# A change to a kernel

A Trainium2 kernel in Tile for eight cores. Each change is traced through the code before it is run; then its result is given, and at the end why.

## The inputs

From the reference program:

~~~python
D_MODEL = 2048
BATCH = 1
SEQ = 256
DEPTH = 2
N_EVEN = (DEPTH + 1) // 2
N_ODD = DEPTH // 2
DN_ALPHA = (2.0 * DEPTH) ** 0.25
DN_BETA = (8.0 * DEPTH) ** -0.25
LN_EPS = 1e-5
CS_BLOCK = 128
POOL_WIDTH = D_MODEL // 2
POOL_WINDOWS = (2, 4, 8, 16)
POOL_GROUPS = len(POOL_WINDOWS)
POOL_GROUP_DIM = POOL_WIDTH // POOL_GROUPS
SB_HEADS = 8
SB_HEAD_DIM = (D_MODEL - POOL_WIDTH) // SB_HEADS
SB_WIDTH = SB_HEADS * SB_HEAD_DIM
SB_BLOCK = 128
EVEN_IN = POOL_WIDTH + 3 * SB_WIDTH
EVEN_MIX = POOL_WIDTH + SB_WIDTH
SGU_WIDTH = D_MODEL
SGU_GROUPS = 8
SGU_GROUP_DIM = SGU_WIDTH // SGU_GROUPS
SGU_CHUNK = 128
ODD_IN = 2 * SGU_WIDTH
FFN_DIM = 5632
N_EXPERTS = 8
TOP_K = 2
EXPERT_DIM = 1408
kernel_name = 'hybrid_pool_stickbreak_sgu_moe_deepnorm'
_first_inputs = setup_float32
_narrow_inputs = setup_float32
~~~

The reference program's inputs, by name, type and shape, before any split over the cores:

~~~text
x: bfloat16 [1, 256, 2048]
even_w_in: bfloat16 [1, 2048, 4096]
even_pool_w: bfloat16 [1, 4, 256, 256]
even_pool_scale: bfloat16 [1, 1024]
even_w_out: bfloat16 [1, 2048, 2048]
even_ln1_g: bfloat16 [1, 2048]
even_ln1_b: bfloat16 [1, 2048]
even_ffn_w_gu: bfloat16 [1, 2048, 11264]
even_ffn_w_down: bfloat16 [1, 5632, 2048]
even_ln2_g: bfloat16 [1, 2048]
even_ln2_b: bfloat16 [1, 2048]
odd_w_in: bfloat16 [1, 2048, 4096]
odd_sgu_ln_g: bfloat16 [1, 2048]
odd_sgu_ln_b: bfloat16 [1, 2048]
odd_sgu_w: bfloat16 [1, 8, 128, 128]
odd_sgu_b: bfloat16 [1, 8, 128]
odd_w_out: bfloat16 [1, 2048, 2048]
odd_ln1_g: bfloat16 [1, 2048]
odd_ln1_b: bfloat16 [1, 2048]
odd_router: bfloat16 [1, 2048, 8]
odd_moe_w_gu: bfloat16 [1, 8, 2048, 2816]
odd_moe_w_down: bfloat16 [1, 8, 1408, 2048]
odd_ln2_g: bfloat16 [1, 2048]
odd_ln2_b: bfloat16 [1, 2048]
~~~

## The kernel

This version passes the check below. Parts that the changes do not touch are left out, as marked.

~~~python
import math
import numpy as np
from concourse import mybir
import concourse.bass as bass
BF = mybir.dt.bfloat16
F32 = mybir.dt.float32
I32 = mybir.dt.int32
ACT = mybir.ActivationFunctionType
ALU = mybir.AluOpType
AX = mybir.AxisListType
G8 = [list(range(8))]
ALPHA = 4.0 ** 0.25
EPS = 1e-5
NEG = -30000.0
A8 = ("core_a", "core_b", "hbm")
def input_shard_spec():
    return {
        "even_pool_w": (None, ("core_a", "core_b"), None, "hbm"),
        "even_pool_scale": (None, A8),
        "odd_sgu_ln_g": (None, A8),
        "odd_sgu_ln_b": (None, A8),
        "odd_sgu_w": (None, A8, None, None),
        "odd_sgu_b": (None, A8, None),
        "odd_moe_w_gu": (None, A8, None, None),
        "odd_moe_w_down": (None, A8, None, None),
    }
# ... lines 27 to 36 left out
    ident = np.eye(128, dtype=np.float32)
# ... lines 38 to 48 left out
    trile = (j <= k).astype(np.float32)
# ... lines 50 to 55 left out
def kernel(tc, ins, outs):
    nc = tc.nc
    V, S, P, T = nc.vector, nc.scalar, nc.gpsimd, nc.tensor
# ... lines 59 to 65 left out
    es = ExitStack()
    cpool = es.enter_context(tc.sbuf_pool(name="const", bufs=1))
    wa = es.enter_context(tc.sbuf_pool(name="wa", bufs=1))
    wb = es.enter_context(tc.sbuf_pool(name="wb", bufs=11))
    ap_ = es.enter_context(tc.sbuf_pool(name="acts", bufs=1))
    pmm = es.enter_context(tc.psum_pool(name="pmm", bufs=2))
    pbig = es.enter_context(tc.psum_pool(name="pbig", bufs=4))
    psm = es.enter_context(tc.psum_pool(name="psm", bufs=2))
    def WA(name, n, off):
        return wa.tile([128, 16, n], BF, name=name, offset=off)
    def WB(name):
        return wb.tile([128, 2048], BF, name=name, tag="wb")
    SYNC, NOSYNC = mybir.DependencyClass.Sync, mybir.DependencyClass.NoSync
    def after(i, j, cls=NOSYNC):
        tc.add_manual_dep(i.ins, j.ins.name, mybir.DependencyInfo(cls, mybir.DependencyReason.DATA), reason="order")
    chain, pend = [], []
    DEPTH = 3
    def wload(us, out, in_, key=None):
        pend.append((us, out, in_, key))
    def emit(ev=None):
        us, out, in_, key = pend.pop(0)
        i = nc.sync.dma_start(out=out() if callable(out) else out, in_=in_)
        if ev is not None:
            after(i, ev, SYNC)
        if len(chain) >= DEPTH:
            after(i, chain[-DEPTH], SYNC)
        if chain:
            after(i, chain[-1])
        chain.append(i)
        return us
    def loads(us, ev=None):
        while us > 0 and pend:
            us -= emit(ev)
            ev = None
    def need(key):
        while any(p[3] == key for p in pend):
            emit()
    x = ins["x"][0]
    cb = cpool.tile([128, 528], BF, name="cb")
    nc.scalar.dma_start(out=cb[:], in_=cb_d[:, :])
    ident, sel, trile, trilt, ones_b = cb[:, 0:128], cb[:, 128:144], cb[:, 144:272], cb[:, 272:400], cb[:, 400:528]
# ... lines 107 to 109 left out
    nc.sync.dma_start(out=xt1[:], in_=x[128:256, :])
    win = ins["even_w_in"][0].rearrange("(c p) f -> p c f", p=128)
    wqk = []
    for i in range(4):
# ... lines 114 to 118 left out
    cf = cpool.tile([128, 1088], F32, name="cf")
# ... lines 120 to 128 left out
    band = cpool.tile([128, 2, 256], BF, name="band")
    nc.sync.dma_start(out=band[:], in_=band_d[bass.ds(pid, 1)].rearrange("a p h t -> (a p) h t"))
    poolw = cpool.tile([128, 2, 128], BF, name="poolw")
    nc.sync.dma_start(out=poolw[:], in_=ins["even_pool_w"][0, 0].rearrange("(j p) d -> p j d", p=128))
    vrow = cpool.tile([128, 128], BF, name="vrow")
    prow = cpool.tile([16, 128], BF, name="prow")
    lnk = ("even_ln1", "even_ln2", "odd_ln1", "odd_ln2")
    for q, k in enumerate(lnk):
        for e, sfx in enumerate("gb"):
            nc.sync.dma_start(out=vrow[(2 * q + e) * 16:(2 * q + e + 1) * 16, :], in_=ins[f"{k}_{sfx}"][0].rearrange("(c p) -> c p", p=128))
    nc.sync.dma_start(out=prow[0:1, :], in_=ins["even_pool_scale"][0:1, :])
    brows = ap_.tile([16, 2048], BF, name="brows", tag="brz")
    wo = [WB("wo0"), WB("wo1")]
    nc.sync.dma_start(out=wo[0][:], in_=ins["even_w_out"][0, bass.ds(pid * 128, 128), :])
    nc.sync.dma_start(out=wo[1][:], in_=ins["even_w_out"][0, bass.ds(pid * 128 + 1024, 128), :])
    xo = WB("xo")
    for h in range(2):
        nc.sync.dma_start(out=xo[h * 16:(h + 1) * 16, :], in_=x[bass.ds(pid * 16 + h * 128, 16), :])
    gusrc = ins["even_ffn_w_gu"][0].rearrange("(c p) f -> p c f", p=128)
    fgu = []
    for g in range(2):
        t = WA(f"fgu{g}", 704, g * 22528)
        for c in range(0, 16, 4):
            for u in range(2):
                wload(1.09, t[:, c:c + 4, u * 352:(u + 1) * 352], gusrc[:, c:c + 4, bass.ds(pid * 704 + u * 5632 + g * 352, 352)])
        fgu.append(t)
    FJ = [(g, o, m) for g in range(2) for o, m in ((0, 128), (128, 128), (256, 96))]
    fd = [None] * 6
    lazy = {}
    def lz(key, mk, idx):
        def f():
            if key not in lazy:
                lazy[key] = mk()
            return idx(lazy[key])
        return f
    for j, (g, o, m) in enumerate(FJ):
        wload(1.59, lz(f"fd{j}", lambda j=j: WB(f"fd{j}"), lambda t, m=m: t[0:m, :]), ins["even_ffn_w_down"][0, bass.ds(pid * 704 + g * 352 + o, m), :], "fd")
    oh = cpool.tile([128, 8], F32, name="oh")
    wload(.1, oh[:], oh_d[bass.ds(pid, 1)].rearrange("a p e -> (a p) e"), "sm")
    rw = cpool.tile([128, 16, 8], BF, name="rw")
    wload(.9, rw[:], ins["odd_router"][0].rearrange("(c p) e -> p c e", p=128), "sm")
    sg = cpool.tile([128, 256], BF, name="sg")
    sb_ = cpool.tile([128, 256], BF, name="sb_")
    wload(.2, sg[:], ins["odd_sgu_ln_g"][0:1, :].broadcast_to([128, 256]), "sm")
    wload(.2, sb_[:], ins["odd_sgu_ln_b"][0:1, :].broadcast_to([128, 256]), "sm")
    sbs = cpool.tile([128, 128], BF, name="sbs")
    wload(.2, sbs[:], ins["odd_sgu_b"][0, 0:1, :].broadcast_to([128, 128]), "sm")
    sw = cpool.tile([128, 128], BF, name="sw")
    wload(.2, sw[:], ins["odd_sgu_w"][0, 0], "sm")
    wload(.2, brows[:], ins["odd_ln1_b"][0:1, :].broadcast_to([16, 2048]), "sm")
    osrc = ins["odd_w_in"][0].rearrange("(c p) f -> p c f", p=128)
    for i in range(4):
        for u in range(2):
            wload(.8, lz(f"wodd{i}", lambda i=i: WB(f"wodd{i}"), lambda t, u=u: t[:].rearrange("p (c f) -> p c f", c=4)[:, :, u * 256:(u + 1) * 256]),
                  osrc[:, 4 * i:4 * i + 4, bass.ds(pid * 256 + u * 2048, 256)], "odd")
    for j in range(2):
        wload(1.59, lz(f"wodo{j}", lambda j=j: WB(f"wodo{j}"), lambda t: t[:]), ins["odd_w_out"][0, bass.ds(pid * 256 + j * 128, 128), :], "odd")
    MG = [(0, 256, 45056, 53248), (256, 256, 61440, 69632), (512, 256, 0, 8192), (1024, 384, 77824, 32768), (768, 256, 16384, 24576)]
    msrc = ins["odd_moe_w_gu"][0, 0].rearrange("(c p) f -> p c f", p=128)
    for f0, n, o0, o1 in MG:
        for c in range(0, 16, 4):
            for u in range(2):
                wload(.8 * n / 256, lz(f"mgu{f0}_{u}", lambda f0=f0, n=n, u=u, o=(o0, o1)[u]: WA(f"mgu{f0}_{u}", n, o), lambda t, c=c: t[:, c:c + 4, :]),
                      msrc[:, c:c + 4, u * 1408 + f0:u * 1408 + f0 + n], f"mgu{f0}")
    MJ = [(f0, f0 // 128 + k, k) for f0, n, _, _ in MG for k in range(n // 128)]
    for j in range(11):
        wload(1.59, lz(f"md{j}", lambda j=j: WB(f"md{j}"), lambda t: t[:]), ins["odd_moe_w_down"][0, 0, j * 128:(j + 1) * 128, :], "md")
    loads(6.5)
    flip = [0]
    def evac(out, in_):
        flip[0] ^= 1
        if flip[0]:
            return V.tensor_copy(out=out, in_=in_)
        return S.activation(out, in_, ACT.Copy)
    epst = cpool.tile([128, 1], F32, name="epst")
    V.memset(epst[:], EPS)
    nhalf = cpool.tile([128, 1], F32, name="nhalf")
    V.memset(nhalf[:], -0.5)
    one_c = cpool.tile([128, 1], F32, name="one_c")
    V.memset(one_c[:], 1.0)
    one1 = cpool.tile([1, 1], F32, name="one1")
    V.memset(one1[:], 1.0)
    LNEXP, SILU, GELU = "natural_log_exp_and_others", "silu_and_others", "gelu_apprx_tanh_and_others"
    def preload(name, prev=None, sync=None):
        i = S.preload_act_table_set(name)
        if prev is not None:
            after(i, prev)
        if sync is not None:
            after(i, sync, SYNC)
        return i
    def exchange(h, dst, src, **kw):
        with tc.collective(replica_groups=G8, shared_outs=[dst], sems=1, stream=f"s{h}") as cc:
            cc.remote_dma_broadcast_einops(dst, src, remote_sem=cc.sems[0], **kw)
            cc.wait_inc(cc.sems[0], 16, acquire=[dst])
    def rs(h, part, recv):
        exchange(h, recv, part, rearrange="R (S a) f -> S (R a) f", sizes={"a": 16})
    def ag(h, dst, src):
        exchange(h, dst, src, repeat="R p f -> S p R f")
    def bc_tok(ap):
        return ap.unsqueeze(1).broadcast_to([128, 16, 16])
    def bc_ch(ap):
        return ap.unsqueeze(2).broadcast_to([128, 16, 16])
    def bc2(ap, n):
        return ap.unsqueeze(1).broadcast_to([128, 16, n])
    def stats(xr, sq, nm, n):
        st = ap_.tile([128, 2 * n], F32, name=f"st{nm}", tag=f"st{nm[1:]}")
        V.tensor_reduce(out=st[:, 0:n], in_=xr.rearrange("p c a -> p a c"), axis=AX.X, op=ALU.add)
        V.tensor_reduce(out=st[:, n:2 * n], in_=sq.rearrange("p c a -> p a c"), axis=AX.X, op=ALU.add)
        return st
    def colstats(st, xr, nm, n, dep=None):
        pst = psm.tile([128, n + 4], F32, name=f"pst{nm}", tag="sm")
# ... lines 240 to 242 left out
        k = ap_.tile([32, 8], F32, name=f"ks{nm}", tag=f"ks{nm[1:]}")
        V.tensor_copy(out=k[0:n, 0:3], in_=pst[0:n, n:n + 3])
        V.scalar_tensor_tensor(out=k[0:n, 3:4], in0=k[0:n, 0:1], scalar=k[0:n, 1:2], in1=epst[0:n, :], op0=ALU.mult, op1=ALU.add)
# ... lines 246 to 252 left out
    class Norm:
        def __init__(self, nm, lk, own_in, own_out):
            self.nm, self.lk, self.own_in, self.own = nm, lk, own_in, own_out
            self.hall = [None, None]
            self.gk, self.bk = vt[:, 32 * lk:32 * lk + 16], vt[:, 32 * lk + 16:32 * lk + 32]
        def front(self, h, recv):
            nm = f"{self.nm}{h}"
            xr = ap_.tile([128, 16, 16], F32, name=f"xr{nm}", tag=f"xr{h}")
            sq = ap_.tile([128, 16, 16], F32, name=f"sq{nm}", tag=f"sq{h}")
            px = psm.tile([128, 16, 16], F32, name=f"px{nm}", tag="sm")
            for c in range(16):
                T.matmul(px[:, c, :], lhsT=recv[:, c * 128:(c + 1) * 128], rhs=sel, start=True, stop=True)
            V.scalar_tensor_tensor(out=xr[:], in0=self.own_in[:, h], scalar=ALPHA, in1=px[:], op0=ALU.mult, op1=ALU.add)
            S.activation(sq[:], xr[:], ACT.Square)
            return xr, stats(xr[:], sq[:], nm, 16)
        def replicate(self, h, rc):
            dg = ap_.tile([16, 16], F32, name=f"dg{self.nm}{h}", tag=f"dg{h}")
            V.tensor_scalar(out=dg[:], in0=id32[0:16, 0:16], scalar1=rc, scalar2=None, op0=ALU.mult)
            pr = psm.tile([128, 16], F32, name=f"pr{self.nm}{h}", tag="sm")
            T.matmul(pr[:], lhsT=ones[0:16, :], rhs=dg[:], start=True, stop=True)
            return pr
        def dmajor(self, h, recv, quota, dep=None):
            nm = self.nm
            xr, st = self.front(h, recv)
            yield
            k, rc, ve = colstats(st, xr[:], f"{nm}{h}", 16, dep)
            V.tensor_tensor(out=xr[:], in0=xr[:], in1=bc_ch(self.gk), op=ALU.mult)
            yield
            pr = self.replicate(h, rc)
            V.tensor_tensor(out=xr[:], in0=xr[:], in1=bc_tok(pr[:]), op=ALU.mult)
            obf = ap_.tile([128, 16, 16], BF, name=f"obf{nm}{h}", tag=f"obf{h}")
            iob = V.tensor_tensor(out=obf[:], in0=xr[:], in1=bc_ch(self.bk), op=ALU.add)
            hall = ap_.tile([128, 8, 16, 16], BF, name=f"hall{nm}{h}", tag=f"hall{h}")
            ag(h, hall[:].rearrange("p r c a -> p r (c a)"), obf[:].rearrange("p c a -> p (c a)"))
            loads(quota, iob)
            V.tensor_tensor(out=self.own[:, h], in0=xr[:], in1=bc_ch(self.bk), op=ALU.add)
            self.hall[h] = hall
            yield
        def routed(self, h, recv, quota, dep=None):
            nm = self.nm
            xr, st = self.front(h, recv)
            yield
            k, rc, ve = colstats(st, xr[:], f"{nm}{h}", 16, dep)
            xb = ap_.tile([128, 16, 16], BF, name=f"xb{nm}{h}", tag=f"obf{h}")
            V.tensor_tensor(out=xb[:], in0=xr[:], in1=bc_ch(self.gk), op=ALU.mult)
            V.tensor_tensor(out=k[0:16, 6:7], in0=ve, in1=rc, op=ALU.mult)
            dgf = ap_.tile([16, 16], F32, name=f"dgf{h}")
            V.tensor_scalar(out=dgf[:], in0=id32[0:16, 0:16], scalar1=k[0:16, 6:7], scalar2=None, op0=ALU.mult)
            dgb = ap_.tile([16, 16], BF, name=f"dgb{h}")
            V.tensor_copy(out=dgb[:], in_=dgf[:])
            yield
            pl = psm.tile([16, 8], F32, name=f"pl{h}", tag="sm")
            for c in range(16):
                T.matmul(pl[:], lhsT=xb[:, c, :], rhs=rw[:, c, :], start=c == 0, stop=False)
            pf = [pbig.tile([16, 4, 128], F32, name=f"pf{nm}{h}{q}", tag="big") for q in range(4)]
            for q in range(4):
                for c in range(4):
                    T.matmul(pf[q][:, c, :], lhsT=xb[:, 4 * q + c, :], rhs=ident, start=c == 0, stop=False)
            T.matmul(pl[:], lhsT=dgf[:], rhs=bw[:], start=False, stop=True)
            tm = ap_.tile([16, 2064], BF, name=f"tm{nm}{h}", tag=f"part{h}")
            lg = ap_.tile([16, 24], F32, name=f"lg{h}")
            V.tensor_scalar(out=lg[:, 0:8], in0=pl[:], scalar1=rc, scalar2=None, op0=ALU.mult)
            V.max(out=lg[:, 8:16], in_=lg[:, 0:8])
            V.tensor_scalar(out=lg[:, 16:17], in0=lg[:, 8:9], scalar1=lg[:, 9:10], scalar2=None, op0=ALU.subtract)
            S.activation(lg[:, 17:18], lg[:, 16:17], ACT.Tanh, scale=0.5)
            for q in range(4):
                T.matmul(pf[q][:].rearrange("p c d -> p (c d)"), lhsT=dgb[:], rhs=brows[:, q * 512:(q + 1) * 512], start=False, stop=True)
                o, i = tm[:, q * 512:(q + 1) * 512], pf[q][:].rearrange("p c d -> p (c d)")
                if q != 1:
                    itm = S.activation(o, i, ACT.Copy, scale=rc)
                else:
                    V.tensor_scalar(out=lg[:, 18:19], in0=lg[:, 17:18], scalar1=-0.5, scalar2=0.5, op0=ALU.mult, op1=ALU.add)
                    e = ap_.tile([16, 16], F32, name=f"eg{h}")
                    V.tensor_scalar(out=e[:, 0:8], in0=lg[:, 0:8], scalar1=lg[:, 9:10], scalar2=lg[:, 18:19], op0=ALU.is_ge, op1=ALU.mult)
                    V.tensor_scalar(out=e[:, 8:16], in0=lg[:, 0:8], scalar1=lg[:, 8:9], scalar2=lg[:, 17:18], op0=ALU.is_equal, op1=ALU.mult)
                    V.tensor_tensor(out=tm[:, 2048:2064].bitcast(F32), in0=e[:, 0:8], in1=e[:, 8:16], op=ALU.add)
                    V.tensor_scalar(out=o, in0=i, scalar1=rc, scalar2=None, op0=ALU.mult)
            all_ = ap_.tile([128, 2064], BF, name=f"htm{nm}{h}", tag=f"hall{h}")
            exchange(h, all_[:].bitcast(F32), tm[:].bitcast(F32), repeat="R a f -> S (R a) f")
            self.hall[h] = all_
            loads(quota, itm)
            V.tensor_tensor(out=xr[:], in0=xr[:], in1=bc_ch(self.gk), op=ALU.mult)
            yield
            pr = self.replicate(h, rc)
            V.tensor_tensor(out=xr[:], in0=xr[:], in1=bc_tok(pr[:]), op=ALU.mult)
            V.tensor_tensor(out=self.own[:, h], in0=xr[:], in1=bc_ch(self.bk), op=ALU.add)
            yield
    preload(LNEXP)
    xT = [ap_.tile([128, 16, 128], BF, name=f"xT{h}", tag=f"hc{h}") for h in range(2)]
    for h, xt in enumerate((xt0, xt1)):
        for b in range(2):
            pt = pbig.tile([128, 8, 128], BF, name=f"pt{h}{b}", tag="big")
            for c in range(8):
                T.transpose(pt[:, c, :], xt[:, (b * 8 + c) * 128:(b * 8 + c + 1) * 128], ident)
            evac(xT[h][:, b * 8:(b + 1) * 8, :], pt[:])
    qk = ap_.tile([128, 2, 256], BF, name="qk", tag="u0")
    pqs = [[(psm if j else pmm).tile([128, 128], F32, name=f"pq{j}{h}", tag="sm" if j else "mm") for h in range(2)] for j in range(2)]
    pvs = [pbig.tile([128, 128], F32, name=f"pv{h}", tag="big") for h in range(2)]
# ... lines 351 to 360 left out
    vv = ap_.tile([128, 2, 128], BF, name="vv", tag="x1")
    for h in range(2):
        evac(vv[:, h, :], pvs[h][:])
    zz = psm.tile([128, 384], F32, name="zz", tag="sm")
    T.matmul(zz[:, 0:256], lhsT=qk[:, 1, 0:128], rhs=qk[:, 0, :], start=True, stop=True)
    T.matmul(zz[:, 256:384], lhsT=qk[:, 1, 128:256], rhs=qk[:, 0, 128:256], start=True, stop=True)
    zs = ap_.tile([128, 384], F32, name="zs", tag="g0")
    V.scalar_tensor_tensor(out=zs[:], in0=zz[:], scalar=1.0 / math.sqrt(128.0), in1=amask, op0=ALU.mult, op1=ALU.add)
    sp = ap_.tile([128, 384], F32, name="sp", tag="g1")
    ex = ap_.tile([128, 384], F32, name="ex", tag="oneg")
# ... lines 371 to 373 left out
    V.scalar_tensor_tensor(out=sp[:], in0=zs[:], scalar=0.0, in1=ex[:], op0=ALU.max, op1=ALU.add)
    ss = psm.tile([128, 384], F32, name="ss", tag="sm")
# ... lines 376 to 379 left out
    V.tensor_tensor(out=zs[:], in0=zs[:], in1=ss[:], op=ALU.subtract)
    aa = ap_.tile([128, 384], BF, name="aa", tag="x0")
    ilast = S.activation(aa[:], zs[:], ACT.Exp)
    pp = ap_.tile([128, 2, 256], BF, name="pp", tag="u1")
    for h in range(2):
        ppp = pbig.tile([128, 256], F32, name=f"ppp{h}", tag="big")
# ... lines 386 to 388 left out
    mixT = ap_.tile([128, 2, 256], BF, name="mixT", tag="m1")
    dT = ap_.tile([128, 2, 256], BF, name="dT", tag="m0")
    pd = psm.tile([128, 2, 256], F32, name="pd", tag="sm")
# ... lines 392 to 395 left out
    V.tensor_copy(out=dT[:], in_=pd[:])
    vt = cpool.tile([128, 129], F32, name="vt")
    pvt = psm.tile([128, 130], BF, name="pvt", tag="sm")
    T.transpose(pvt[:, 0:128], vrow[:], ident)
    T.transpose(pvt[:, 128:129], prow[0:1, :], ident[0:1, 0:1])
    V.tensor_copy(out=vt[:], in_=pvt[:, 0:129])
    py = pmm.tile([128, 256], F32, name="py", tag="mm")
    for j in range(2):
        T.matmul(py[:], lhsT=poolw[:, j, :], rhs=dT[:, j, :], start=j == 0, stop=j == 1)
    V.tensor_scalar(out=mixT[:, 0, :], in0=py[:], scalar1=vt[:, 128:129], scalar2=None, op0=ALU.mult)
    pov = pmm.tile([128, 256], F32, name="pov", tag="mm")
    T.matmul(pov[:, 0:128], lhsT=vv[:, 0, :], rhs=aa[:, 0:128], start=True, stop=True)
    T.matmul(pov[:, 128:256], lhsT=vv[:, 0, :], rhs=aa[:, 128:256], start=True, stop=False)
    T.matmul(pov[:, 128:256], lhsT=vv[:, 1, :], rhs=aa[:, 256:384], start=False, stop=True)
    V.tensor_copy(out=mixT[:, 1, :], in_=pov[:])
    own = ap_.tile([128, 2, 16, 16], F32, name="own")
    po = psm.tile([128, 16, 32], BF, name="po", tag="sm")
    for c in range(16):
        T.transpose(po[:, c, :], xo[0:32, c * 128:(c + 1) * 128], ident[0:32, 0:32])
    for h in range(2):
        V.tensor_copy(out=own[:, h], in_=po[:, :, h * 16:(h + 1) * 16])
    def out_proj(h, lhs_list, rhs_list, nm, quota):
        part = ap_.tile([128, 2064], BF, name=f"part{nm}{h}", tag=f"part{h}")
        n = len(lhs_list)
        pb = [pbig.tile([128, 512], F32, name=f"pb{nm}{h}{q}", tag="big") for q in range(4)]
        for i in range(n):
            for q in range(4):
                T.matmul(pb[q][:], lhsT=lhs_list[i], rhs=rhs_list[i][:, q * 512:(q + 1) * 512], start=i == 0, stop=i == n - 1)
        for q in range(4):
            iev = evac(part[:, q * 512:(q + 1) * 512], pb[q][:])
        recv = ap_.tile([128, 2048], BF, name=f"recv{nm}{h}", tag=f"recv{h}")
        rs(h, part[:, 0:2048], recv[:])
        if quota:
            loads(quota, iev)
        return recv
    ownB = ap_.tile([128, 2, 16, 16], F32, name="ownB")
    na = Norm("a", 0, own, ownB)
    nb = Norm("b", 1, ownB, own)
    nn = Norm("c", 2, own, ownB)
    es.enter_context(tc.manual_schedule(engines={mybir.EngineType.PE}))
    recvs = [out_proj(h, [mixT[:, j, h * 128:(h + 1) * 128] for j in range(2)], wo, "a", (2.1, 3.2)[h]) for h in range(2)]
    pre = preload(SILU, prev=ilast)
    for h in range(2):
        for _ in na.dmajor(h, recvs[h], (2.1, 24)[h]):
            pass
    actT = ap_.tile([128, 11, 256], BF, name="actT", tag="actT")
    def gu(h, j):
        g, o, m = FJ[j]
        pg = pmm.tile([128, 2, 128], F32, name=f"pgf{h}{j}", tag="mm")
        for u in range(2):
            for c in range(16):
                T.matmul(pg[0:m, u, :], lhsT=fgu[g][:, c, u * 352 + o:u * 352 + o + m], rhs=na.hall[h][:, :, c, :], start=c == 0, stop=c == 15)
        sl = ap_.tile([128, 128], F32, name=f"slf{h}{j}", tag=f"u{j % 2}")
        isl = S.activation(sl[0:m, :], pg[0:m, 0, :], ACT.Silu)
        after(isl, pre)
        V.tensor_tensor(out=actT[0:m, j, h * 128:(h + 1) * 128], in0=sl[0:m, :], in1=pg[0:m, 1, :], op=ALU.mult)
        return isl
    def fdown(h):
        need("fd")
        return out_proj(h, [actT[0:FJ[j][2], j, h * 128:(h + 1) * 128] for j in range(6)], [lazy[f"fd{j}"][0:FJ[j][2]] for j in range(6)], "b", (9, 2.4)[h])
    for j in range(6):
        gu(0, j)
    lb0 = nb.dmajor(0, fdown(0), 8)
    need("sm")
    pw = psm.tile([128, 128], BF, name="pw", tag="sm")
    T.transpose(pw[:], sw[:], ident)
    wT = ap_.tile([128, 128], BF, name="wT")
    V.tensor_tensor(out=wT[:], in0=pw[:], in1=trile, op=ALU.mult)
    vtb = cpool.tile([128, 16, 16], BF, name="vtb")
    V.tensor_copy(out=vtb[:], in_=bc_ch(vt[:, 80:96]))
    pbw = psm.tile([16, 8], F32, name="pbw", tag="sm")
    for c in range(16):
        T.matmul(pbw[:], lhsT=vtb[:, c, :], rhs=rw[:, c, :], start=c == 0, stop=c == 15)
    bw = cpool.tile([16, 8], F32, name="bw")
    V.tensor_copy(out=bw[:], in_=pbw[:])
    gu(1, 0)
    gu(1, 1)
    next(lb0)
    gu(1, 2)
    next(lb0)
    gu(1, 3)
    next(lb0)
    gu(1, 4)
    isl = gu(1, 5)
    r1 = fdown(1)
    pre = preload(GELU, prev=isl)
    def wou(c):
        return lazy[f"wodd{c // 4}"][:, (c % 4) * 512:(c % 4) * 512 + 512]
    pus, vgs, balls, uTs = {}, {}, {}, {}
    def sgu_copy(h):
        hc = ap_.tile([128, 16, 128], BF, name=f"hc{h}", tag=f"hc{h}")
        for q in range(4):
            o = hc[:, 4 * q:4 * q + 4].rearrange("p c (r a) -> p c r a", a=16)
            i = nb.hall[h][:, :, 4 * q:4 * q + 4].rearrange("p r c a -> p c r a")
            if q % 2:
                S.activation(o, i, ACT.Copy)
            else:
                V.tensor_copy(out=o, in_=i)
        return hc
    def sgu_u(h, j):
        if j == 0:
            pus[h] = pmm.tile([128, 2, 128], F32, name=f"pu{h}", tag="mm")
        for c in range(16):
            T.matmul(pus[h][:, j, :], lhsT=wou(c)[:, j * 128:(j + 1) * 128], rhs=nb.hall[h][:, :, c, :], start=c == 0, stop=c == 15)
        if j == 1:
            uTs[h] = ap_.tile([128, 2, 128], F32, name=f"uT{h}", tag=f"u{h}")
            i = S.activation(uTs[h][:], pus[h][:], ACT.Gelu_apprx_tanh)
            after(i, pre)
            return i
    def sgu_v(h, hc):
        pvv = pmm.tile([128, 256], F32, name=f"pvv{h}", tag="mm")
        for c in range(16):
            T.matmul(pvv[:], lhsT=hc[:, c, :], rhs=wou(c)[:, 256:512], start=c == 0, stop=c == 15)
        vg = ap_.tile([128, 256], F32, name=f"vg{h}", tag=f"g{h}")
        after(S.activation(vg[:], pvv[:], ACT.Gelu_apprx_tanh), pre)
        bst = ap_.tile([128, 6], F32, name=f"bst{h}")
        ibs = V.bn_stats(out=bst[:], in_=vg[:])
        ball = ap_.tile([128, 8, 6], F32, name=f"ball{h}")
        ag(h, ball[:], bst[:])
        loads(2.4, ibs)
        iv = V.tensor_tensor(out=vg[:], in0=vg[:], in1=sg[:], op=ALU.mult)
        vgs[h], balls[h] = vg, ball
        return iv
    def sgu_mix(h):
        vg, ball, uT = vgs[h], balls[h], uTs[h]
        mv = ap_.tile([128, 2], F32, name=f"mv{h}")
        V.bn_aggr(out=mv[:], in_=ball[:].rearrange("p r f -> p (r f)"))
        rst2 = ap_.tile([128, 1], F32, name=f"rst2{h}")
        V.tensor_scalar(out=rst2[:], in0=mv[:, 1:2], scalar1=EPS, scalar2=None, op0=ALU.add)
        P.tensor_tensor(out=rst2[:], in0=rst2[:], in1=nhalf[:], op=ALU.pow)
        V.tensor_scalar(out=mv[:, 1:2], in0=mv[:, 0:1], scalar1=rst2[:], scalar2=-1.0, op0=ALU.mult, op1=ALU.mult)
        cc_ = ap_.tile([128, 256], F32, name=f"cc{h}", tag=f"m{h}")
        V.scalar_tensor_tensor(out=cc_[:], in0=sg[:], scalar=mv[:, 1:2], in1=sb_[:], op0=ALU.mult, op1=ALU.add)
        vln = ap_.tile([128, 256], BF, name=f"vln{h}", tag=f"vln{h}")
        V.scalar_tensor_tensor(out=vln[:], in0=vg[:], scalar=rst2[:], in1=cc_[:], op0=ALU.mult, op1=ALU.add)
        pm = psm.tile([128, 2, 128], F32, name=f"pm{h}", tag="sm")
        for j in range(2):
            T.matmul(pm[:, j, :], lhsT=vln[:, j * 128:(j + 1) * 128], rhs=wT[:], start=True, stop=True)
        tmp = ap_.tile([128, 2, 128], F32, name=f"mt{h}", tag=f"m{h}")
        V.tensor_tensor(out=tmp[:], in0=pm[:], in1=sbs[:].unsqueeze(1).broadcast_to([128, 2, 128]), op=ALU.add)
        mx = ap_.tile([128, 2, 128], BF, name=f"mx{h}", tag=f"x{h}")
        V.tensor_tensor(out=mx[:], in0=tmp[:], in1=uT[:], op=ALU.mult)
        return out_proj(h, [mx[:, j, :] for j in range(2)], [lazy["wodo0"], lazy["wodo1"]], "c", 2.4)
    need("odd")
    hc = sgu_copy(0)
    sgu_u(0, 0)
    iv = sgu_v(0, hc)
    lb1 = nb.dmajor(1, r1, 3.2, iv)
    next(lb1)
    sgu_u(0, 1)
    next(lb1)
    next(lb1)
    r0 = sgu_mix(0)
    hc = sgu_copy(1)
    sgu_u(1, 0)
    iv = sgu_v(1, hc)
    lc0 = nn.routed(0, r0, 3.2, iv)
    iu = sgu_u(1, 1)
    pre = preload(SILU, prev=iu)
    next(lc0)
    next(lc0)
    next(lc0)
    lc1 = nn.routed(1, sgu_mix(1), 99)
    gates = []
    oneg = ap_.tile([128, 2, 256], BF, name="oneg", tag="oneg")
    ohT = ap_.tile([128, 2, 2, 128], BF, name="ohT", tag="ohT")
    actT = ap_.tile([128, 11, 256], BF, name="actT2", tag="actT")
    sls = [ap_.tile([128, 128], F32, name=f"slm{j}", tag=f"u{j}") for j in range(2)]
    V.memset(actT[:], 0.0)
    pgm = [pmm.tile([128, 2, 128], F32, name=f"pgm{j}", tag="mm") for j in range(2)]
    for j in range(2):
        V.memset(pgm[j][:], 0.0)
        V.memset(sls[j][:], 0.0)
    cnt0 = ap_.tile([128, 1], F32, name="cnt0")
    R = {}
    def route(h):
        htm = nn.hall[h]
        jk = ap_.tile([128, 8], F32, name=f"jk{h}")
        gt = ap_.tile([128, 1], F32, name=f"gt{h}")
        V.tensor_tensor(out=jk[:], in0=htm[:, 2048:2064].bitcast(F32), in1=oh[:], op=ALU.mult)
        V.tensor_reduce(out=gt[:], in_=jk[:], axis=AX.X, op=ALU.add)
        mkb = ap_.tile([128, 1], BF, name=f"mkb{h}")
        mk = ap_.tile([128, 1], F32, name=f"mk{h}")
        V.tensor_scalar(out=mkb[:], in0=gt[:], scalar1=0.0, scalar2=None, op0=ALU.is_gt)
        V.tensor_scalar(out=mk[:], in0=gt[:], scalar1=0.0, scalar2=None, op0=ALU.is_gt)
        pp_ = psm.tile([128, 2], F32, name=f"ppos{h}", tag="sm")
        T.matmul(pp_[:, 0:1], lhsT=trilt, rhs=mkb[:], start=True, stop=True)
        T.matmul(pp_[:, 1:2], lhsT=ones_b, rhs=mkb[:], start=True, stop=True)
        pos = ap_.tile([128, 2], F32, name=f"pos{h}")
        V.tensor_copy(out=pos[:], in_=pp_[:])
        cnt = ap_.tile([1, 4], I32, name=f"cnt{h}")
        V.tensor_scalar(out=cnt[:, 0:1], in0=pos[0:1, 1:2], scalar1=1.0, scalar2=None, op0=ALU.max)
        onel = ap_.tile([128, 128], BF, name=f"onel{h}", tag=f"x{h}")
        V.tensor_scalar(out=onel[:], in0=iota[:, 0:128], scalar1=pos[:, 0:1], scalar2=mk[:], op0=ALU.is_equal, op1=ALU.mult)
        if h == 0:
            V.tensor_copy(out=cnt[:, 1:2], in_=pos[0:1, 1:2])
            V.tensor_copy(out=cnt0[:], in_=pos[:, 1:2])
            R["off"] = V.value_load(cnt[0:1, 1:2], min_val=0, max_val=128)
        else:
            c2 = ap_.tile([1, 1], F32, name="c2")
            V.tensor_tensor(out=c2[:], in0=pos[0:1, 1:2], in1=cnt0[0:1, :], op=ALU.add)
            V.tensor_scalar(out=c2[:], in0=c2[:], scalar1=128.5, scalar2=511.0, op0=ALU.is_ge, op1=ALU.mult)
            V.tensor_scalar(out=cnt[:, 1:2], in0=c2[:], scalar1=1.0, scalar2=None, op0=ALU.add)
        R[h] = (htm, gt, mk, pos, cnt, onel)
        gates.append(gt)
    def gather(h):
        htm, gt, mk, pos, cnt, onel = R[h]
        hg = ap_.tile([128, 16, 128], BF, name=f"hg{h}", tag=f"hc{h}")
        for q in range(4):
            pgt = pbig.tile([128, 4, 128], F32, name=f"pgt{h}{q}", tag="big")
            for k in range(4):
                c = q * 4 + k
                T.matmul(pgt[:, k, :], lhsT=htm[:, c * 128:(c + 1) * 128], rhs=onel[:], start=True, stop=True)
            evac(hg[:, q * 4:q * 4 + 4, :], pgt[:])
        regs = {}
        for nm, eng in (("T", T), ("S", S)):
            n = eng.value_load(cnt[0:1, 0:1], min_val=1, max_val=128)
            r0 = eng.shape_register(h)
            eng.move_shape([r0], [[(1, n)]])
            regs[nm] = r0
        R["hg", h], R["regs", h] = hg, regs
    def onehots(h):
        htm, gt, mk, pos, cnt, onel = R[h]
        if h == 0:
            V.tensor_scalar(out=oneg[:, 0, :], in0=iota, scalar1=pos[:, 0:1], scalar2=mk[:], op0=ALU.is_equal, op1=ALU.mult)
        else:
            V.tensor_tensor(out=pos[:, 0:1], in0=pos[:, 0:1], in1=cnt0[:], op=ALU.add)
            V.tensor_scalar(out=oneg[:, 1, :], in0=iota, scalar1=pos[:, 0:1], scalar2=mk[:], op0=ALU.is_equal, op1=ALU.mult)
            bregs = {}
            for nm, eng in (("T", T), ("S", S), ("V", V)):
                n = eng.value_load(cnt[0:1, 1:2], min_val=1, max_val=512)
                r0 = eng.shape_register(2)
                eng.move_shape([r0], [[(1, n)]])
                bregs[nm] = r0
            R["bregs"] = bregs
        pot = psm.tile([128, 2, 128], BF, name=f"pot{h}", tag="sm")
        for b in range(2):
            T.transpose(pot[:, b, :], oneg[:, h, b * 128:(b + 1) * 128], ident)
        V.tensor_copy(out=ohT[:, :, h, :], in_=pot[:])
    def mgu_block(h, t):
        f0, j, kk = MJ[t]
        need(f"mgu{f0}")
        pg, hg, regs = pgm[t % 2], R["hg", h], R["regs", h]
        for u in range(2):
            for c in range(16):
                T.matmul(pg[:, u, :].shape_from_register(regs["T"]), lhsT=lazy[f"mgu{f0}_{u}"][:, c, kk * 128:(kk + 1) * 128],
                         rhs=hg[:, c, :].shape_from_register(regs["T"]), start=c == 0, stop=c == 15)
        sl = sls[t % 2]
        isl = S.activation(sl[:].shape_from_register(regs["S"]), pg[:, 0, :].shape_from_register(regs["S"]), ACT.Silu)
        after(isl, pre)
        o = actT[:, j, 0:128] if h == 0 else actT[:, j, bass.ds(R["off"], 128)]
        V.tensor_tensor(out=o, in0=sl[:], in1=pg[:, 1, :], op=ALU.mult)
    route(0)
    gather(0)
    next(lc1)
    mgu_block(0, 0)
    mgu_block(0, 1)
    next(lc1)
    mgu_block(0, 2)
    mgu_block(0, 3)
    next(lc1)
    next(lc0)
    mgu_block(0, 4)
    onehots(0)
    mgu_block(0, 5)
    next(lc1)
    for t in range(6, 9):
        mgu_block(0, t)
    route(1)
    mgu_block(0, 9)
    gather(1)
    mgu_block(0, 10)
    mgu_block(1, 0)
    onehots(1)
    bregs = R["bregs"]
    for t in range(1, 11):
        mgu_block(1, t)
    y0 = ap_.tile([128, 2048], BF, name="y0", tag="hall0")
    y1 = ap_.tile([128, 2048], BF, name="y1", tag="hall1")
    V.memset(y1[:], 0.0)
    rB, sB, vB = bregs["T"], bregs["S"], bregs["V"]
    parts = [ap_.tile([128, 2064], BF, name=f"partd{h}", tag=f"part{h}") for h in range(2)]
    recvs = [ap_.tile([128, 2048], BF, name=f"recvd{h}", tag=f"recv{h}") for h in range(2)]
    need("md")
    md = [lazy[f"md{j}"] for j in range(11)]
    def down(q):
        cs = slice(q * 512, (q + 1) * 512)
        pd0 = pbig.tile([128, 512], F32, name=f"pd0{q}", tag="big")
        for i in range(11):
            T.matmul(pd0[:], lhsT=actT[:, i, 0:128], rhs=md[i][:, cs], start=i == 0, stop=i == 10)
        evac(y0[:, cs], pd0[:])
        pd1 = pbig.tile([128, 512], F32, name=f"pd1{q}", tag="big")
        for i in range(11):
            T.matmul(pd1[:].shape_from_register(rB), lhsT=actT[:, i, 128:256], rhs=md[i][:, cs].shape_from_register(rB), start=i == 0, stop=i == 10)
        if q % 2:
            V.tensor_copy(out=y1[:, cs].shape_from_register(vB), in_=pd1[:].shape_from_register(vB))
        else:
            S.activation(y1[:, cs].shape_from_register(sB), pd1[:].shape_from_register(sB), ACT.Copy)
    def scatter(q):
        cs = slice(q * 512, (q + 1) * 512)
        for h in range(2):
            pb = (pmm if h else psm).tile([128, 512], F32, name=f"pbs{h}{q}", tag="mm" if h else "sm")
            T.matmul(pb[:], lhsT=ohT[:, 0, h, :], rhs=y0[:, cs], start=True, stop=False)
            T.matmul(pb[:].shape_from_register(rB), lhsT=ohT[:, 1, h, :], rhs=y1[:, cs].shape_from_register(rB), start=False, stop=True)
            if h:
                V.tensor_scalar(out=parts[h][:, cs], in0=pb[:], scalar1=gates[h][:], scalar2=None, op0=ALU.mult)
            else:
                S.activation(parts[h][:, cs], pb[:], ACT.Copy, scale=gates[h][:])
        if q % 2:
            ds = slice((q - 1) * 512, (q + 1) * 512)
# ... lines 706 to 712 left out
    brz = ap_.tile([32, 2048], BF, name="brz", tag="brz")
    nc.sync.dma_start(out=brz[:], in_=ins["odd_ln2_b"][0:1, :].broadcast_to([32, 2048]))
    gk = vt[:, 96:112]
    xr = ap_.tile([128, 16, 32], F32, name="xrz", tag="hc0")
    sq = ap_.tile([128, 16, 32], F32, name="sqz", tag="hc1")
    for d in range(2):
        sl = slice(d * 8, (d + 1) * 8)
        px = psm.tile([128, 8, 2, 16], F32, name=f"pxz{d}", tag="sm")
# ... lines 721 to 726 left out
    k, rc, ve = colstats(st, xr[:], "zz", 32)
    xb = ap_.tile([128, 16, 32], BF, name="xbz", tag="actT")
    V.tensor_tensor(out=xb[:], in0=xr[:], in1=gk.unsqueeze(2).broadcast_to([128, 16, 32]), op=ALU.mult)
    V.tensor_tensor(out=k[:, 6:7], in0=ve, in1=rc, op=ALU.mult)
    dgb = ap_.tile([32, 32], BF, name="dgbz")
    V.tensor_scalar(out=dgb[:], in0=id32[0:32, :], scalar1=k[:, 6:7], scalar2=None, op0=ALU.mult)
    tm = ap_.tile([32, 2064], BF, name="tmz", tag="part0")
    pf = [pbig.tile([32, 4, 128], F32, name=f"pfz{q}", tag="big") for q in range(4)]
# ... lines 735 to 744 left out
    for h in range(2):
        og = ap_.tile([128, 2048], BF, name=f"og{h}", tag=f"hall{h}")
# ... lines 747 to 750 left out
~~~

## The check

Each version is built for the chip and then run in the instruction-level simulator with its race detector on. The run must end, and the outputs must be finite and agree with the reference within bounds. A version can fail by a data race, a semaphore race, a deadlock, NaN or inf, wrong values, a read of memory that it has not written, or a refusal by the build. The simulator fills memory that was never written with NaN and refuses most reads of bytes that still belong to an earlier tile. Tile gives a tile its slot at its first write; tiles of one tag take their slots in the order in which the code first writes them, while other ready work may be reordered; a deadlock over slots is found when the kernel is built. The race detector takes semaphore waits and drains, with what follows from them, as order. Queue order serves between TensorE's matmuls and transposes, except in the row-tile case below; on another engine it does not order a compute instruction's write after an earlier compute instruction's read, whatever the distance. It also counts as data races, when nothing orders them, two engines on one PSUM bank and 32-partition quadrant, reads included; two matmuls from different row tiles of one tiling mode into one bank and quadrant; and two Pool instructions in which different Q7 cores both read or both write the same 16 partitions, the cores being counted from each operand's start partition. A wait on an engine's compute instruction covers its earlier compute instructions. Most reads of SBUF or PSUM bytes last written under another tensor's name are refused, padding included.

## Change 1, to the kernel above

~~~diff
--- before.py
+++ after.py
@@ -137,7 +137,7 @@
         for e, sfx in enumerate("gb"):
             nc.sync.dma_start(out=vrow[(2 * q + e) * 16:(2 * q + e + 1) * 16, :], in_=ins[f"{k}_{sfx}"][0].rearrange("(c p) -> c p", p=128))
     nc.sync.dma_start(out=prow[0:1, :], in_=ins["even_pool_scale"][0:1, :])
-    brows = ap_.tile([16, 2048], BF, name="brows", tag="brz")
+    brows = ap_.tile([1, 2048], BF, name="brows", tag="brz")
     wo = [WB("wo0"), WB("wo1")]
     nc.sync.dma_start(out=wo[0][:], in_=ins["even_w_out"][0, bass.ds(pid * 128, 128), :])
     nc.sync.dma_start(out=wo[1][:], in_=ins["even_w_out"][0, bass.ds(pid * 128 + 1024, 128), :])
@@ -175,7 +175,7 @@
     wload(.2, sbs[:], ins["odd_sgu_b"][0, 0:1, :].broadcast_to([128, 128]), "sm")
     sw = cpool.tile([128, 128], BF, name="sw")
     wload(.2, sw[:], ins["odd_sgu_w"][0, 0], "sm")
-    wload(.2, brows[:], ins["odd_ln1_b"][0:1, :].broadcast_to([16, 2048]), "sm")
+    wload(.1, brows[:], ins["odd_ln1_b"][0:1, :], "sm")
     osrc = ins["odd_w_in"][0].rearrange("(c p) f -> p c f", p=128)
     for i in range(4):
         for u in range(2):
@@ -298,35 +298,34 @@
             V.tensor_tensor(out=k[0:16, 6:7], in0=ve, in1=rc, op=ALU.mult)
             dgf = ap_.tile([16, 16], F32, name=f"dgf{h}")
             V.tensor_scalar(out=dgf[:], in0=id32[0:16, 0:16], scalar1=k[0:16, 6:7], scalar2=None, op0=ALU.mult)
-            dgb = ap_.tile([16, 16], BF, name=f"dgb{h}")
-            V.tensor_copy(out=dgb[:], in_=dgf[:])
             yield
             pl = psm.tile([16, 8], F32, name=f"pl{h}", tag="sm")
             for c in range(16):
                 T.matmul(pl[:], lhsT=xb[:, c, :], rhs=rw[:, c, :], start=c == 0, stop=False)
-            pf = [pbig.tile([16, 4, 128], F32, name=f"pf{nm}{h}{q}", tag="big") for q in range(4)]
-            for q in range(4):
-                for c in range(4):
-                    T.matmul(pf[q][:, c, :], lhsT=xb[:, 4 * q + c, :], rhs=ident, start=c == 0, stop=False)
             T.matmul(pl[:], lhsT=dgf[:], rhs=bw[:], start=False, stop=True)
             tm = ap_.tile([16, 2064], BF, name=f"tm{nm}{h}", tag=f"part{h}")
             lg = ap_.tile([16, 24], F32, name=f"lg{h}")
             V.tensor_scalar(out=lg[:, 0:8], in0=pl[:], scalar1=rc, scalar2=None, op0=ALU.mult)
             V.max(out=lg[:, 8:16], in_=lg[:, 0:8])
             V.tensor_scalar(out=lg[:, 16:17], in0=lg[:, 8:9], scalar1=lg[:, 9:10], scalar2=None, op0=ALU.subtract)
-            S.activation(lg[:, 17:18], lg[:, 16:17], ACT.Tanh, scale=0.5)
+            self.tanh = S.activation(lg[:, 17:18], lg[:, 16:17], ACT.Tanh, scale=0.5)
+            e = ap_.tile([16, 16], F32, name=f"eg{h}")
             for q in range(4):
-                T.matmul(pf[q][:].rearrange("p c d -> p (c d)"), lhsT=dgb[:], rhs=brows[:, q * 512:(q + 1) * 512], start=False, stop=True)
-                o, i = tm[:, q * 512:(q + 1) * 512], pf[q][:].rearrange("p c d -> p (c d)")
-                if q != 1:
+                pf = pbig.tile([16, 4, 128], F32, name=f"pf{nm}{h}{q}", tag="big")
+                for c in range(4):
+                    T.matmul(pf[:, c, :], lhsT=xb[:, 4 * q + c, :], rhs=ident, start=True, stop=True)
+                o, i = tm[:, q * 512:(q + 1) * 512], pf[:].rearrange("p c d -> p (c d)")
+                if q % 2:
                     itm = S.activation(o, i, ACT.Copy, scale=rc)
+                    if q == 3:
+                        after(itm, self.tanh)
                 else:
+                    V.tensor_scalar(out=o, in0=i, scalar1=rc, scalar2=None, op0=ALU.mult)
+                if q == 2:
                     V.tensor_scalar(out=lg[:, 18:19], in0=lg[:, 17:18], scalar1=-0.5, scalar2=0.5, op0=ALU.mult, op1=ALU.add)
-                    e = ap_.tile([16, 16], F32, name=f"eg{h}")
+                    V.tensor_scalar(out=e[:, 8:16], in0=lg[:, 0:8], scalar1=lg[:, 8:9], scalar2=lg[:, 17:18], op0=ALU.is_equal, op1=ALU.mult)
                     V.tensor_scalar(out=e[:, 0:8], in0=lg[:, 0:8], scalar1=lg[:, 9:10], scalar2=lg[:, 18:19], op0=ALU.is_ge, op1=ALU.mult)
-                    V.tensor_scalar(out=e[:, 8:16], in0=lg[:, 0:8], scalar1=lg[:, 8:9], scalar2=lg[:, 17:18], op0=ALU.is_equal, op1=ALU.mult)
                     V.tensor_tensor(out=tm[:, 2048:2064].bitcast(F32), in0=e[:, 0:8], in1=e[:, 8:16], op=ALU.add)
-                    V.tensor_scalar(out=o, in0=i, scalar1=rc, scalar2=None, op0=ALU.mult)
             all_ = ap_.tile([128, 2064], BF, name=f"htm{nm}{h}", tag=f"hall{h}")
             exchange(h, all_[:].bitcast(F32), tm[:].bitcast(F32), repeat="R a f -> S (R a) f")
             self.hall[h] = all_
@@ -432,7 +431,7 @@
     na = Norm("a", 0, own, ownB)
     nb = Norm("b", 1, ownB, own)
     nn = Norm("c", 2, own, ownB)
-    es.enter_context(tc.manual_schedule(engines={mybir.EngineType.PE}))
+    es.enter_context(tc.manual_schedule(engines={mybir.EngineType.PE, mybir.EngineType.DVE}))
     recvs = [out_proj(h, [mixT[:, j, h * 128:(h + 1) * 128] for j in range(2)], wo, "a", (2.1, 3.2)[h]) for h in range(2)]
     pre = preload(SILU, prev=ilast)
     for h in range(2):
@@ -453,32 +452,6 @@
     def fdown(h):
         need("fd")
         return out_proj(h, [actT[0:FJ[j][2], j, h * 128:(h + 1) * 128] for j in range(6)], [lazy[f"fd{j}"][0:FJ[j][2]] for j in range(6)], "b", (9, 2.4)[h])
-    for j in range(6):
-        gu(0, j)
-    lb0 = nb.dmajor(0, fdown(0), 8)
-    need("sm")
-    pw = psm.tile([128, 128], BF, name="pw", tag="sm")
-    T.transpose(pw[:], sw[:], ident)
-    wT = ap_.tile([128, 128], BF, name="wT")
-    V.tensor_tensor(out=wT[:], in0=pw[:], in1=trile, op=ALU.mult)
-    vtb = cpool.tile([128, 16, 16], BF, name="vtb")
-    V.tensor_copy(out=vtb[:], in_=bc_ch(vt[:, 80:96]))
-    pbw = psm.tile([16, 8], F32, name="pbw", tag="sm")
-    for c in range(16):
-        T.matmul(pbw[:], lhsT=vtb[:, c, :], rhs=rw[:, c, :], start=c == 0, stop=c == 15)
-    bw = cpool.tile([16, 8], F32, name="bw")
-    V.tensor_copy(out=bw[:], in_=pbw[:])
-    gu(1, 0)
-    gu(1, 1)
-    next(lb0)
-    gu(1, 2)
-    next(lb0)
-    gu(1, 3)
-    next(lb0)
-    gu(1, 4)
-    isl = gu(1, 5)
-    r1 = fdown(1)
-    pre = preload(GELU, prev=isl)
     def wou(c):
         return lazy[f"wodd{c // 4}"][:, (c % 4) * 512:(c % 4) * 512 + 512]
     pus, vgs, balls, uTs = {}, {}, {}, {}
@@ -516,13 +489,18 @@
         iv = V.tensor_tensor(out=vg[:], in0=vg[:], in1=sg[:], op=ALU.mult)
         vgs[h], balls[h] = vg, ball
         return iv
-    def sgu_mix(h):
-        vg, ball, uT = vgs[h], balls[h], uTs[h]
+    mvs = {}
+    def sgu_mixa(h):
+        ball = balls[h]
         mv = ap_.tile([128, 2], F32, name=f"mv{h}")
         V.bn_aggr(out=mv[:], in_=ball[:].rearrange("p r f -> p (r f)"))
         rst2 = ap_.tile([128, 1], F32, name=f"rst2{h}")
         V.tensor_scalar(out=rst2[:], in0=mv[:, 1:2], scalar1=EPS, scalar2=None, op0=ALU.add)
         P.tensor_tensor(out=rst2[:], in0=rst2[:], in1=nhalf[:], op=ALU.pow)
+        mvs[h] = mv, rst2
+    def sgu_mixb(h):
+        vg, uT = vgs[h], uTs[h]
+        mv, rst2 = mvs[h]
         V.tensor_scalar(out=mv[:, 1:2], in0=mv[:, 0:1], scalar1=rst2[:], scalar2=-1.0, op0=ALU.mult, op1=ALU.mult)
         cc_ = ap_.tile([128, 256], F32, name=f"cc{h}", tag=f"m{h}")
         V.scalar_tensor_tensor(out=cc_[:], in0=sg[:], scalar=mv[:, 1:2], in1=sb_[:], op0=ALU.mult, op1=ALU.add)
@@ -535,38 +513,71 @@
         V.tensor_tensor(out=tmp[:], in0=pm[:], in1=sbs[:].unsqueeze(1).broadcast_to([128, 2, 128]), op=ALU.add)
         mx = ap_.tile([128, 2, 128], BF, name=f"mx{h}", tag=f"x{h}")
         V.tensor_tensor(out=mx[:], in0=tmp[:], in1=uT[:], op=ALU.mult)
+        return mx
+    def sgu_out(h, mx):
         return out_proj(h, [mx[:, j, :] for j in range(2)], [lazy["wodo0"], lazy["wodo1"]], "c", 2.4)
+    for j in range(6):
+        gu(0, j)
+    lb0 = nb.dmajor(0, fdown(0), 8)
+    need("sm")
+    pw = psm.tile([128, 128], BF, name="pw", tag="sm")
+    T.transpose(pw[:], sw[:], ident)
+    wT = ap_.tile([128, 128], BF, name="wT")
+    V.tensor_tensor(out=wT[:], in0=pw[:], in1=trile, op=ALU.mult)
+    vtb = cpool.tile([128, 16, 16], BF, name="vtb")
+    V.tensor_copy(out=vtb[:], in_=bc_ch(vt[:, 80:96]))
+    pbw = psm.tile([16, 8], F32, name="pbw", tag="sm")
+    for c in range(16):
+        T.matmul(pbw[:], lhsT=vtb[:, c, :], rhs=rw[:, c, :], start=c == 0, stop=c == 15)
+    bw = cpool.tile([16, 8], F32, name="bw")
+    V.tensor_copy(out=bw[:], in_=pbw[:])
+    gu(1, 0)
+    gu(1, 1)
+    next(lb0)
+    gu(1, 2)
+    next(lb0)
+    gu(1, 3)
+    next(lb0)
+    gu(1, 4)
     need("odd")
     hc = sgu_copy(0)
+    isl = gu(1, 5)
+    r1 = fdown(1)
     sgu_u(0, 0)
+    pre = preload(GELU, prev=isl)
     iv = sgu_v(0, hc)
     lb1 = nb.dmajor(1, r1, 3.2, iv)
     next(lb1)
     sgu_u(0, 1)
     next(lb1)
     next(lb1)
-    r0 = sgu_mix(0)
+    sgu_mixa(0)
+    mx = sgu_mixb(0)
     hc = sgu_copy(1)
     sgu_u(1, 0)
+    r0 = sgu_out(0, mx)
     iv = sgu_v(1, hc)
     lc0 = nn.routed(0, r0, 3.2, iv)
-    iu = sgu_u(1, 1)
-    pre = preload(SILU, prev=iu)
     next(lc0)
+    sgu_u(1, 1)
     next(lc0)
+    sgu_mixa(1)
     next(lc0)
-    lc1 = nn.routed(1, sgu_mix(1), 99)
+    pre = preload(SILU, prev=nn.tanh)
+    mx = sgu_mixb(1)
+    r1 = sgu_out(1, mx)
+    lc1 = nn.routed(1, r1, 99)
     gates = []
     oneg = ap_.tile([128, 2, 256], BF, name="oneg", tag="oneg")
     ohT = ap_.tile([128, 2, 2, 128], BF, name="ohT", tag="ohT")
+    actF = actT
     actT = ap_.tile([128, 11, 256], BF, name="actT2", tag="actT")
     sls = [ap_.tile([128, 128], F32, name=f"slm{j}", tag=f"u{j}") for j in range(2)]
-    V.memset(actT[:], 0.0)
     pgm = [pmm.tile([128, 2, 128], F32, name=f"pgm{j}", tag="mm") for j in range(2)]
     for j in range(2):
         V.memset(pgm[j][:], 0.0)
         V.memset(sls[j][:], 0.0)
-    cnt0 = ap_.tile([128, 1], F32, name="cnt0")
+    cnt0 = ap_.tile([128, 1], F32, name="cntz")
     R = {}
     def route(h):
         htm = nn.hall[h]
@@ -598,14 +609,20 @@
             V.tensor_scalar(out=cnt[:, 1:2], in0=c2[:], scalar1=1.0, scalar2=None, op0=ALU.add)
         R[h] = (htm, gt, mk, pos, cnt, onel)
         gates.append(gt)
+    def gather_pre(h):
+        R["pg", h] = [pbig.tile([128, 4, 128], F32, name=f"pgt{h}{q}", tag="big") for q in range(4)]
+        for q in range(4):
+            for k in range(4):
+                c = q * 4 + k
+                T.matmul(R["pg", h][q][:, k, :], lhsT=brows[0:1, c * 128:(c + 1) * 128], rhs=ones_b[0:1, :], start=k == 0, stop=False)
     def gather(h):
         htm, gt, mk, pos, cnt, onel = R[h]
         hg = ap_.tile([128, 16, 128], BF, name=f"hg{h}", tag=f"hc{h}")
         for q in range(4):
-            pgt = pbig.tile([128, 4, 128], F32, name=f"pgt{h}{q}", tag="big")
+            pgt = R["pg", h][q]
             for k in range(4):
                 c = q * 4 + k
-                T.matmul(pgt[:, k, :], lhsT=htm[:, c * 128:(c + 1) * 128], rhs=onel[:], start=True, stop=True)
+                T.matmul(pgt[:, k, :], lhsT=htm[:, c * 128:(c + 1) * 128], rhs=onel[:], start=False, stop=k == 3)
             evac(hg[:, q * 4:q * 4 + 4, :], pgt[:])
         regs = {}
         for nm, eng in (("T", T), ("S", S)):
@@ -645,6 +662,7 @@
         after(isl, pre)
         o = actT[:, j, 0:128] if h == 0 else actT[:, j, bass.ds(R["off"], 128)]
         V.tensor_tensor(out=o, in0=sl[:], in1=pg[:, 1, :], op=ALU.mult)
+    gather_pre(0)
     route(0)
     gather(0)
     next(lc1)
@@ -654,25 +672,29 @@
     mgu_block(0, 2)
     mgu_block(0, 3)
     next(lc1)
+    mgu_block(0, 4)
     next(lc0)
-    mgu_block(0, 4)
     onehots(0)
+    V.memset(actT[:, :, 128:256], 0.0)
     mgu_block(0, 5)
     next(lc1)
-    for t in range(6, 9):
-        mgu_block(0, t)
+    gather_pre(1)
+    mgu_block(0, 6)
+    mgu_block(0, 7)
     route(1)
+    mgu_block(0, 8)
+    gather(1)
     mgu_block(0, 9)
-    gather(1)
     mgu_block(0, 10)
     mgu_block(1, 0)
     onehots(1)
     bregs = R["bregs"]
     for t in range(1, 11):
         mgu_block(1, t)
+        if t == 3:
+            y1 = ap_.tile([128, 2048], BF, name="y1", tag="hall1")
+            V.memset(y1[:], 0.0)
     y0 = ap_.tile([128, 2048], BF, name="y0", tag="hall0")
-    y1 = ap_.tile([128, 2048], BF, name="y1", tag="hall1")
-    V.memset(y1[:], 0.0)
     rB, sB, vB = bregs["T"], bregs["S"], bregs["V"]
     parts = [ap_.tile([128, 2064], BF, name=f"partd{h}", tag=f"part{h}") for h in range(2)]
     recvs = [ap_.tile([128, 2048], BF, name=f"recvd{h}", tag=f"recv{h}") for h in range(2)]
~~~

### Trace

1. Hunks in order.
   - `brows` shrinks to `[1, 2048]`, tag `brz`.
   - Its load becomes one row, cost .1.
   - `routed` drops `dgb` and the `brows` matmuls, takes one `pf` at a time from `big`, swaps V and S by q, and keeps `self.tanh`.
   - DVE joins the manual schedule.
   - The gu/fdown block moves below the helpers. `need("odd")` and `sgu_copy(0)` now come before `gu(1, 5)`.
   - `sgu_mix` splits into `sgu_mixa`, `sgu_mixb`, `sgu_out`; the SILU preload follows `nn.tanh`.
   - The whole `actT2` memset goes, replaced by one on columns 128:256.
   - `cnt0` is renamed `cntz`.
   - `gather_pre` is added and `gather` accumulates onto it.
   - The expert order is shuffled, and `y1` is zeroed after t == 3.

2. Mathematics of the moved bias. Before, `tm` was rc·(xb^T + dgb·brows), and `dgb` carries ve·rc, so the second term became the bias. Now `tm` = rc·xb^T, and `gather_pre` gives every slot column brows[c·128+p]·1, with `onel` adding the token row. A filled slot gets its token plus the bias once. `self.own` is built from `xr` separately, and logits keep `dgf` and `bw`. The gate order in `e` only swaps two independent writes.

3. What do empty slots hold now? The bias instead of 0. With a count of 0, `n` is 1, so slot 0 gets a finite expert output. `onel` and `oneg` carry `mk`, so `ohT` is zero there; finite times zero adds nothing. Harmless.

4. PSUM flags in `gather_pre`. `pgt` is [128, 4, 128] F32, 2048 bytes, one bank. k = 0 has `start=True` with M = 128, clearing bits over the bank in all four quadrants. k = 1, 2, 3 use `start=False`, find clear bits in their own columns and overwrite. In `gather` all four find set bits and add. This is the Trainium skill's first idiom for groups sharing a bank. `stop` is only on k = 3; on the chip `last_mm` has no effect. A builder objection cannot be read from the lines.

5. Operands. `lhsT=brows[0:1, ...]` and `rhs=ones_b[0:1, :]` are both BF at partition 0, K = 1, N = 128. All K = 1 matmuls use one row tile; the K = 128 ones are another tiling mode, so no two row tiles of one mode meet. `brows` row 0 is written by the `"sm"` load, emitted before `need("sm")` returns.

6. `pf` per q: four matmuls with `start=True` on disjoint columns. Later starts clear bits, not data, and nothing accumulates. All 512 columns of each q are written, then read by V (q 0, 2) or S (q 1, 3). `tm[:, 2048:2064]` is written at q == 2, after `lg[:, 17:18]` from tanh. All 2064 columns exist before the exchange.

7. Does DVE in code order deadlock on slots? The dangerous shape is a V first write waiting for a release that needs a later V or PE instruction. The old `cnt0` had the name of `cnt{h}` at h = 0. If names give the tag, its copy would wait for the value loads of `cnt`, one of them a later V load. `cntz` removes that.

8. Other tags in code order.
   - `u0`, `u1`: slf, uT0, uT1, slm. The slm memsets follow `sgu_mixb(1)`, which reads uT1.
   - `m0`, `m1`: cc is read by vln before mt is written.
   - `x0`, `x1`: mx is consumed by `sgu_out` before `onel`.
   - `hc0`, `hc1`: hc is read in `sgu_v`, then hg.
   - `part0`: partc0 is sent before tmc0, whose input comes from that exchange.
   - `hall1`: htm is last read in `gather(1)`; `y1` comes four blocks later.
   No inversion there.

9. `big`, four slots. `gather_pre(0)` takes four once the c1 evacuations, earlier in DVE order, finish; `gather(0)` drains them. The `pf` of lc1 comes at its third `next`. `gather_pre(1)` follows its fourth and holds four through `mgu_block(0, 6)`, `(0, 7)`, `route(1)`, `(0, 8)`; these use only `mm` and `sm`. `down` starts after `gather(1)`. Closed by that order.

10. `sm` and `mm`, two each. Every px, pl, pr, pm, pp_, pot is read by V soon after its matmuls. On `mm`, pus0 and pvv0 are read before pus1 and pvv1 need slots. pgm takes slots after uT1 and vg1. What `colstats` does between is partly left out.

11. Does `need("odd")` move a load before something it waits on? The 24 quota at the second `na.dmajor` emits 3 fgu (3.27), 6 fd (9.54), sm now 1.9, and wodd 6.4: 21.11. Adding wodo0 gives 22.70 and wodo1 24.29. So `odd` is already queued there and the move emits nothing. wodo1 needs the slot of fd0, freed by `fdown(1)`, which does not need wodo1. Later `loads` calls keep their order.

12. `sgu_copy(0)` now stands on V before `gu(1, 5)`'s multiply, waiting for `nb.hall[0]`. That gather is issued in the third `next(lb0)`, before, on every core alike. No cycle. `sgu_mixa(1)` waits for `ball1`, issued in `sgu_v(1)`; also earlier.

13. Closures. `gu(1, 5)` and `fdown(1)` run before `actT` is rebound, and `gu(1, 5)` before `pre` becomes GELU. `sgu_u(1, 1)` runs before `pre` becomes SILU; `mgu_block` sees SILU. `actF` merely keeps a reference; `lazy` already keeps tiles whose slots are reused, so that does not hold a slot.

14. Activation tables. lc0's tanh now runs under the GELU set. Whether that set has Tanh is not stated, but the skill's ScalarE notes say a back-end pass places a load before each activation needing one. uT1 is no longer named as the SILU preload's predecessor; tanh depends on `pl` matmuls issued after uT1's, so uT1 is ready well ahead.

15. `actT2` without the full memset. MJ's j values are 0..5, 8, 9, 10, 6, 7, all 11, so h = 0 writes columns 0:128 of each. The memset covers 128:256 before `mgu_block(1, 0)` writes at `off`. `down` reads only written columns. `sls` and `pgm` remain zeroed first.

16. `brz` shares `brows`'s slot. Its DMA must now wait for `gather_pre(1)`, far before the tail. `y1` is fully zeroed before `down` writes register-shaped columns.

17. Weighing. No certain fault was met. The riskiest new access is `gather` adding onto `gather_pre`'s bank, closed by `start=k == 0` on a 128-partition first matmul. Next is a slot cycle under ordered DVE in the partly left-out tail. The forecast is a pass.

Verdict before the run: it passes the check (chance of passing: 80 in 100).

### Result

The version passed the check.

## Why change 1 passed

A near version deadlocked:

~~~text
concourse.bass_interp.DeadlockException: Deadlock detected!
Tile brz_2904 (needed by I-2905, InstDMACopy from kernel.py::736) is waiting for a slot of tag 'brz' (without tag= or offset=, a tile's tag is its name) of pool 'acts' (bufs=1); all of that tag's slots are held by brows_160.
Tile cnt0_1643 (needed by I-1682, InstTensorCopy from kernel.py::603) is waiting for a slot of tag 'cnt0' (without tag= or offset=, a tile's tag is its name) of pool 'acts' (bufs=1); all of that tag's slots are held by cnt0_1677.
If the tiles on a line above must be live at the same time, raise bufs= for their tag or give some of them another tag.
[cut]
~~~

From that version to this one:

~~~diff
--- before.py
+++ after.py
@@ -578,5 +578,5 @@
         V.memset(pgm[j][:], 0.0)
         V.memset(sls[j][:], 0.0)
-    cnt0 = ap_.tile([128, 1], F32, name="cnt0")
+    cnt0 = ap_.tile([128, 1], F32, name="cntz")
     R = {}
     def route(h):
~~~

The place that broke in the near version is `route(0)`, once DVE joins the manual schedule. There V writes `cnt` (named `cnt0` at h = 0), then copies `pos` into the tile that later serves as `cnt0`, and only then does `V.value_load(cnt[0:1, 1:2], ...)` read `cnt`. T and S load from `cnt` later still, in `gather(0)`.

The near version gave both tiles the name `cnt0`. Its message says that a tile without tag= or offset= takes its name as its tag, and that cnt0_1643, needed by the copy I-1682, waits for a slot (bufs=1) held by cnt0_1677. That slot is freed only after the reads of `cnt`, and the V load among them stands behind the copy in code order. `name="cntz"` gives the copy its own slot. The brz line likely only follows: `brows` is held until `gather_pre(1)`, which cannot be reached.

The unchanged kernel has the same shared name. There only PE is scheduled by hand, so V's load could move ahead of the copy, and T and S are not behind it.

The deciding rule comes from the message: without tag= or offset=, the tag is the tile's name, here the `name=` string. The build found the deadlock, so that version was never run in the simulator.

On a chip. No chip run of this version is shown, and a pass in the simulator leaves that open.

The trace in hindsight. The forecast was right. Step 7 decided it, correctly but hedged with "If names give the tag"; the message settles that. Two side claims are false. Step 8 says "`y1` comes four blocks later": after `gather(1)` come blocks (0, 9), (0, 10), (1, 0), (1, 1), (1, 2) and (1, 3), six in all. Step 9 says "the c1 evacuations, earlier in DVE order": `evac` alternates, so two of the four are on ScalarE, which is not manually scheduled. Step 1's "The expert order is shuffled" is loose: the `mgu_block` calls keep their order, and only the calls between them move. Step 11's sums recount correctly. Step 14's Tanh table and "ready well ahead" are guesses. Steps 10 and 17 lean partly on left-out lines, and step 5's tiling modes are argued without a printed rule. The pass settles the slot order and the `stop` only on k = 3 for this build and simulator only.

To carry over. When an engine is put under code order, list every pair of untagged tiles of one pool with bufs=1 whose `name=` strings can coincide, f-strings expanded, and check that no first write on that engine precedes the same engine's last read of the slot's holder.
